# A change to a kernel

A Trainium2 kernel in raw Bass. Each change is traced through the code before it is run; then its result is given, and at the end why.

## The inputs

From the reference program:

~~~python
D_MODEL = 1024
BATCH = 1
SEQ = 1024
DEPTH = 1
HEAD_DIM = 64
N_SB_HEADS = 8
N_FOX_HEADS = 8
D_SB = N_SB_HEADS * HEAD_DIM
D_FOX = N_FOX_HEADS * HEAD_DIM
D_MIX = D_SB + D_FOX
D_IN = 3 * D_SB + 3 * D_FOX + D_MIX + N_FOX_HEADS
Q_BLOCK = 128
EPS = 1e-6
kernel_name = "hybrid_stickbreaking_fox_adaln"
_drawn_inputs = setup_inputs
def setup_inputs(seed: int = 0) -> dict:
    key = jax.random.key(seed)
    ks = jax.random.split(key, 12)
    x = jax.random.normal(ks[0], (BATCH, SEQ, D_MODEL), jnp.float32)
    c = jax.random.normal(ks[1], (BATCH, D_MODEL), jnp.float32)
    w_ada = jax.random.normal(ks[2], (DEPTH, D_MODEL, 3 * D_MODEL), jnp.float32) * (0.1 * D_MODEL ** -0.5)
    b_ada = jax.random.normal(ks[3], (DEPTH, 3 * D_MODEL), jnp.float32) * 0.02
    g_norm = 1.0 + 0.02 * jax.random.normal(ks[4], (DEPTH, D_MODEL), jnp.float32)
    w_in = jax.random.normal(ks[5], (DEPTH, D_MODEL, D_IN), jnp.float32) * (D_MODEL ** -0.5)
    b_f = (jnp.linspace(1.0, 6.0, N_FOX_HEADS, dtype=jnp.float32)[None, :]
           + 0.1 * jax.random.normal(ks[6], (DEPTH, N_FOX_HEADS), jnp.float32))
    g_grp = 1.0 + 0.02 * jax.random.normal(ks[7], (DEPTH, D_MIX), jnp.float32)
    w_out = jax.random.normal(ks[8], (DEPTH, D_MIX, D_MODEL), jnp.float32) * (D_MIX ** -0.5)
    g_final = 1.0 + 0.02 * jax.random.normal(ks[9], (D_MODEL,), jnp.float32)
    return {"x": x, "c": c, "w_ada": w_ada, "b_ada": b_ada, "g_norm": g_norm,
            "w_in": w_in, "b_f": b_f, "g_grp": g_grp, "w_out": w_out, "g_final": g_final}
def setup_inputs(seed=0):
    import zlib
    import numpy as np
    out = dict(_drawn_inputs(seed))
    spreads = {}
    factors = {'g_norm': 3.303, 'g_grp': 5.587, 'g_final': 2.848}
    for name, (base, spread) in spreads.items():
        noise = np.random.default_rng([zlib.crc32(name.encode()), seed]).standard_normal(out[name].shape)
        drawn = base * np.exp(spread * noise) if base else spread * noise
        out[name] = __import__('jax').numpy.asarray(drawn.astype(out[name].dtype))
    for name, factor in factors.items():
        out[name] = (out[name] * factor).astype(out[name].dtype)
    return out
~~~

## The kernel

This version passes the check below. Parts that the changes do not touch are left out, as marked.

~~~python
from contextlib import ExitStack
import numpy as np
import concourse.bass as bass
from concourse import mybir
def hybrid_trunk_kernel(nc, x, x_t, c, w_ada_t, const_cols, w_blocks, w_f, w_out, g_final, identity, out):
    fp32 = mybir.dt.float32
    fp32r = mybir.dt.float32r
    bf16 = mybir.dt.bfloat16
    ALU = mybir.AluOpType
    ACT = mybir.ActivationFunctionType
    P = 128
    SEQ, D = x.shape
    HD = 64
    DC = D // P
    TB = SEQ // P
    HALF = 512
    NHALF = SEQ // HALF
    N_TYPE = 512
    PAIRS = 2 * N_TYPE // P
    STEPS = 2 * TB
    UNITS = PAIRS * STEPS
# ... lines 22 to 44 left out
    N_FIRST = 4
    F_LO = 32
    units = [(p, kind, h) for h in range(NHALF) for p, kind in blocks[:N_FIRST]]
# ... lines 48 to 55 left out
    first_pieces = [(0, 0), (0, 1), (0, 2)]
    for d in range(3, DC):
        first_pieces += [(1, d - 3), (0, d)]
    first_pieces += [(1, d) for d in range(DC - 3, DC)]
    all_units = list(range(UNITS))
    S_PIECE = numbered([(g, j) for g in all_units for j in range(len(pieces(g)))])
    SB_PIECE = numbered([(g, j) for g in all_units if is_sb(g) for j in range(len(pieces(g)))])
    FX_PIECE = numbered([(g, j) for g in all_units if not is_sb(g) for j in range(len(pieces(g)))])
# ... lines 64 to 71 stand in the diff
    for g in all_units + [UNITS]:
        p, i = g // STEPS, g % STEPS
        if g < UNITS and i == V_STEPS[0] and p + 1 < PAIRS:
# ... lines 75 to 81 stand in the diff
    T_ITEM = numbered(t_items)
    T_HI = numbered([e for e in t_items if e[0] != "SS"])
    LO_UNITS = numbered([u for u in units if u[1] != "v"])
    LAST = PAIRS - 1
# ... lines 86 to 103 left out
    x_tiles = x.rearrange("(t p) d -> t p d", p=P)
# ... lines 105 to 108 left out
    with ctx:
        def sb(name, shape, dt=fp32):
            return ctx.enter_context(nc.sbuf_tensor(name, shape, dt))
        def sem(name):
            return ctx.enter_context(nc.semaphore(name))
        y_dram = nc.dram_tensor("y_scratch", (PAIRS, P, SEQ), fp32, kind="Internal").ap()
        y_split_dram = nc.dram_tensor("y_split_scratch", (PAIRS, P, 2, SEQ), fp32, kind="Internal").ap()
        w_split_dram = nc.dram_tensor("w_split_scratch", (NHALF, 2, P, DC, HALF), fp32, kind="Internal").ap()
        c_dram = nc.dram_tensor("forget_scratch", (8, SEQ), fp32, kind="Internal").ap()
# ... lines 118 to 124 stand in the diff
        w_lo = sb("w_lo", [P, 2, DC, P], fp32r)
        def sb_with_early(name, shape, early_shapes):
            base = (nc.sbuf_base + 31) // 32 * 32
            whole = sb(name, shape, fp32r)
            size = 4
            for n in shape[1:]:
                size *= n
            assert nc.sbuf_base == base + size
            early, at = [], base
            for i, early_shape in enumerate(early_shapes):
                early.append(nc.alloc_sbuf_tensor_at(f"{name}_early{i}", early_shape, fp32, offset=at))
# ... lines 136 to 141 stand in the diff
        pt_lo, (roots,) = sb_with_early("pt_lo", [P, TB, 2 * P], [[P, 2, HALF]])
        work = sb("work", [P, 9, SEQ])
        U = [work[:, 0, :], work[:, 1, :]]
        R = [work[:, 2, :], work[:, 3, :]]
        CUM = [work[:, 4, :], work[:, 5, :]]
# ... lines 147 to 152 stand in the diff
        ident = sb("ident", [P, P])
        ident_bf = sb("ident_bf", [P, P], bf16)
        mask_f = sb("mask_f", [P, 2, P])
        mask_bf = sb("mask_bf", [P, 2, P], bf16)
        ones_square = sb("ones", [P, P])
        ones = ones_square[:, 0:1]
        small = sb("small", [P, 192])
# ... lines 160 to 165 left out
        ss_x = small[:, 72:80]
        rms_v = small[:, 80:96]
# ... lines 168 to 170 left out
        ss_o = small[:, 144:160]
# ... lines 172 to 178 left out
        psum = ctx.enter_context(nc.psum_tensor("psum", [P, 8, 512], fp32))
        PROJ = [psum[:, i, :] for i in range(8)]
        SCORE = [psum[:, 2, :], psum[:, 3, :], psum[:, 4, :]]
        TRANS = [psum[:, 5, :], psum[:, 6, :]]
# ... lines 183 to 190 stand in the diff
        s_xscaled = sem("s_xscaled")
        s_wa = [sem(f"s_wa{i}") for i in range(9)]
# ... lines 193 to 202 left out
        s_hlo = sem("s_hlo")
# ... lines 204 to 214 left out
        s_plo = sem("s_plo")
# ... lines 216 to 227 left out
        s_t = sem("s_t")
        s_thi = sem("s_thi")
        s_tfree = sem("s_tfree")
        s_pv = sem("s_pv")
# ... lines 232 to 237 stand in the diff
        s_ylo = sem("s_ylo")
        s_grow = sem("s_grow")
# ... lines 240 to 248 left out
        s_ypl = [sem(f"s_ypl{i}") for i in range(PAIRS - 2)]
# ... lines 250 to 265 left out
        s_xr = [sem(f"s_xr{i}") for i in range(TB)]
        s_store = [sem(f"s_store{i}") for i in range(TB)]
# ... lines 268 to 274 stand in the diff
        def x_room(th, d):
            return x_late[:, d:d + 2, :] if th else work[:, d // 2, :].rearrange("p (a n) -> p a n", a=2)
        def raw_of(b):
            return (w_raw[:], w_early[:, 0], w_early[:, 1], w_f_raw[:])[b] if b < N_FIRST else w_raw[:]
# ... lines 279 to 300 left out
        SQUARES = U[0]
# ... lines 302 to 318 left out
        def _(sp):
# ... lines 320 to 332 left out
            def load_x(th, j):
                sp.dma_start(x_room(th, 2 * j),
                             x_t[th, 2 * j:2 * j + 2].rearrange("c p n -> p c n")).then_inc(s_x[4 * th + j], 16)
            for j in range(4):
                load_x(0, j)
            for n in range(2):
# ... lines 339 to 349 stand in the diff
                load_ada(n)
# ... lines 351 to 393 left out
            def load_x_again(n):
                if n == 0:
                    sp.wait_ge(s_ylo, Y_SPLIT[LAST - 1])
                    for slot in range(2):
# ... lines 398 to 404 stand in the diff
                    sp.wait_ge(s_zst[n - 5], 16)
                sp.dma_start(Z[n], x_tiles[sb_tiles[n]]).then_inc(s_xr[n], 16)
# ... lines 407 to 410 left out
            for g in range(UNITS):
# ... lines 412 to 447 left out
                if i == (3 if p else FORGET_AT + 2) and p % 2 == 0:
                    if p >= 2:
                        sp.wait_ge(s_logit, FX_PIECE[p * STEPS - 1, 1])
# ... lines 451 to 455 left out
            sp.wait_ge(s_logit, FX_PIECE[UNITS - 1, 1])
# ... lines 457 to 463 stand in the diff
            load_z(2)
# ... lines 465 to 469 left out
        def _(pool):
            nc.gpsimd.memset(mask_f[:], 0.0).then_inc(s_mask, 1)
            nc.gpsimd.memset(w_parts(N_FIRST - 1)[0].bitcast(fp32), 0.0).then_inc(s_fzero, 1)
# ... lines 473 to 532 left out
            def sb_probs(g):
                n = (g % TB + 1) * P
                pool.wait_ge(s_scan, SB_UNIT[g])
                nc.gpsimd.tensor_tensor(U[g % 2][:, 0:n - 1], U[g % 2][:, 0:n - 1], R[g % 2][:, 1:n],
                                        ALU.mult).then_inc(s_prob, 1)
            def fx_probs(g):
                n = (g % TB + 1) * P
                pool.wait_ge(s_inv, FX_UNIT[g])
                nc.gpsimd.tensor_scalar(U[g % 2][:, 0:n], U[g % 2][:, 0:n], row_inv[:, g % 2:g % 2 + 1], 1.0,
                                        ALU.mult, ALU.mult).then_inc(s_prob, 1)
            def gate_pair(p):
# ... lines 544 to 552 stand in the diff
            for g in range(UNITS):
                p, i = g // STEPS, g % STEPS
                if g + 1 < UNITS and not is_sb(g + 1):
                    fx_probs(g + 1)
                if g + 2 < UNITS and is_sb(g + 2):
# ... lines 558 to 565 stand in the diff
                before = (p, i - 1)
# ... lines 567 to 570 left out
                if (p, i) == (LAST - 1, STEPS - 2):
                    pool.wait_ge(s_score, S_PIECE[LAST * STEPS - 1, 1])
# ... lines 573 to 576 left out
                if p == LAST:
# ... lines 578 to 592 left out
                    if i == 12:
                        pool.wait_ge(s_score, S_PIECE[LAST * STEPS + TB - 1, 1])
                        load_y_parts(5)
            pool.wait_ge(s_pvd, GROUPS)
            pool.wait_ge(s_t, T_ITEM["T", UNITS - 1, 1])
            nc.gpsimd.tensor_tensor(SQUARES, O_T, O_T, ALU.mult).then_inc(s_sq, 1)
        @block.scalar
        def _(act):
            act.dma_start(ident[:], identity).then_inc(s_id, 16)
# ... lines 602 to 604 left out
            act.wait_ge(s_c, 16)
# ... lines 606 to 619 stand in the diff
            def roots_down(h):
                act.wait_ge(s_rdown, h + 1)
                nc.scalar.activation(roots[:, h, :], psum[:, ROOT_BANK[h], :], ACT.Copy).then_inc(s_rall, 1)
# ... lines 623 to 632 left out
            def h_piece(n):
                th, d = first_pieces[n]
# ... lines 635 to 637 left out
            def proj_out(u, first=True, second=True):
                p, kind, th = units[u]
# ... lines 640 to 654 left out
                if kind == "q":
                    nc.scalar.activation(stacks[0:HD, st, 0, 0, cols], bank[0:HD, :], ACT.Copy, scale=SCALE)
# ... lines 657 to 664 stand in the diff
                        act.wait_ge(s_wlo, len(blocks))
# ... lines 666 to 672 left out
            def scores_out(g):
                for j, (a, e) in enumerate(pieces(g)):
                    if is_sb(g):
# ... lines 676 to 678 left out
                        if j == 0 and g >= 2:
                            act.wait_ge(s_t, T_ITEM["T", g - 2, len(tgroups(g - 2)) - 1])
# ... lines 681 to 684 left out
                if not is_sb(g):
                    n = (g % TB + 1) * P
                    act.wait_ge(s_max, FX_UNIT[g])
                    nc.scalar.activation(U[g % 2][:, 0:n], U[g % 2][:, 0:n], ACT.Exp, bias=neg_max[:, g % 2:g % 2 + 1],
                                         accum_out=row_sum[:, g % 2:g % 2 + 1]).then_inc(s_exp, 1)
            def values_out(q):
                a = (q // (TB // 2)) % 2
                act.wait_ge(s_pv, q + 1)
                if q >= 2:
# ... lines 694 to 699 stand in the diff
                if (p, j) == (1, 0):
                    act.wait_ge(s_ada, 3 * DC)
                bank = TRANS[(n - 1) % 2].rearrange("p (b d) -> p b d", d=P)
                for a in range(2):
                    last = nc.scalar.activation(v_stack[:, p % 2, a, 4 * j:4 * j + 4, 0:HD],
                                                bank[:, :, a * HD:(a + 1) * HD], ACT.Copy)
                last.then_inc(s_thi, 1)
            def pt_out(g):
                for j, (a, e) in enumerate(tgroups(g)):
                    n = T_ITEM["T", g, j]
                    act.wait_ge(s_t, n)
# ... lines 711 to 718 left out
            def last_squares():
                assert D == 2 ** (2 * (D.bit_length() // 2))
                t = TB - 1
                for half, done, sums in ((0, s_finh, ss_x[:, t:t + 1]), (1, s_fin, ss_last)):
                    act.wait_ge(done, 1 if half == 0 else TB)
                    place = (t % 2) * D + half * HALF
                    nc.scalar.activation(pt_hi[:].rearrange("p a n -> p (a n)")[:, place:place + HALF],
                                         RES[t][:, half * HALF:(half + 1) * HALF], ACT.Square, scale=D ** -0.5,
                                         accum_out=sums).then_inc(s_fsq, 1)
# ... lines 728 to 730 left out
            def final_square(t):
                act.wait_ge(s_fin, t + 1)
                nc.scalar.activation(pt_hi[:].rearrange("p a n -> p (a n)")[:, (t % 2) * D:(t % 2 + 1) * D], RES[t],
                                     ACT.Square, accum_out=ss_x[:, t:t + 1]).then_inc(s_fsq, 1)
                act.wait_ge(s_rv, 5 + t)
# ... lines 736 to 752 stand in the diff
                proj_out(u)
            def forget_sums():
                act.wait_ge(s_plo, LO_UNITS[-1, "f", 1])
# ... lines 756 to 758 left out
                act.wait_ge(s_fa, 2)
# ... lines 760 to 778 stand in the diff
                if g == FORGET_AT:
                    forget_sums()
                scores_first = g + 2 < UNITS and is_sb(g + 2)
                if scores_first:
                    scores_out(g + 2)
                if i % 2 == 1 and u < len(units):
# ... lines 785 to 791 left out
            nc.scalar.activation(rms_s[:, TB:2 * TB], rms_v[:, TB:2 * TB], ACT.Sqrt).then_inc(s_rs, 1)
# ... lines 793 to 803 left out
        def _(dve):
            refined = [0]
            def inverse_root(y, v, s, t, number):
# ... lines 807 to 810 left out
                nc.vector.tensor_tensor(t, y, y, ALU.mult).then_inc(s_rn, 1)
                dve.wait_ge(s_rn, steps + 2)
                nc.vector.tensor_tensor(t, t, v, ALU.mult).then_inc(s_rn, 1)
                dve.wait_ge(s_rn, steps + 3)
                nc.vector.tensor_scalar(t, t, -0.5, 1.5, ALU.mult, ALU.add).then_inc(s_rn, 1)
                dve.wait_ge(s_rn, steps + 4)
                nc.vector.tensor_tensor(y, y, t, ALU.mult).then_inc(s_rn, 1)
                dve.wait_ge(s_rn, steps + 5)
                refined[0] += 5
# ... lines 820 to 832 stand in the diff
            nc.vector.memset(ss_o, 0.0).then_inc(s_ones, 1)
            dve.wait_ge(s_id, 16)
            nc.vector.tensor_copy(ident_bf[:], ident[:]).then_inc(s_maskb, 1)
# ... lines 836 to 838 left out
            nc.vector.tensor_tensor(CUM[0], CUM[0], CUM[1], ALU.mult).then_inc(s_cact, 1)
            dve.wait_ge(s_cact, 1)
            def ada_column(n):
# ... lines 842 to 844 left out
                nc.vector.tensor_tensor_reduce(out=stage, in0=stage, in1=CUM[0], scale=1.0, scalar=0.0,
                                               op0=ALU.mult, op1=ALU.add,
                                               accum_out=ada[:, col:col + 1]).then_inc(s_ada, 1)
            def norm_columns(d):
                dve.wait_ge(s_ada, 2 * d + 2)
                nc.vector.tensor_tensor(ada[:, d:d + 1], ada[:, d:d + 1], b_ada_sb[:, d:d + 1], ALU.add)
                nc.vector.scalar_tensor_tensor(out=a_cols[:, d:d + 1], in0=ada[:, DC + d:DC + d + 1],
                                               scalar=b_ada_sb[:, DC + d:DC + d + 1], in1=g_norm_sb[:, d:d + 1],
                                               op0=ALU.add, op1=ALU.mult).then_inc(s_acol, 1)
            dve.wait_ge(s_const, 16)
            nc.vector.tensor_scalar(b_ada_sb[:, DC:2 * DC], b_ada_sb[:, DC:2 * DC], 1.0, None,
                                    ALU.add).then_inc(s_b1, 1)
            dve.wait_ge(s_b1, 1)
# ... lines 858 to 863 stand in the diff
                nc.vector.scalar_tensor_tensor(out=spare[:, n % 2, :], in0=x_tile(th, d), scalar=a_cols[:, d:d + 1],
                                               in1=roots[:, th, :], op0=ALU.mult, op1=ALU.mult).then_inc(s_xscaled, 1)
            def h_lo_piece(n):
                th, d = first_pieces[n]
                dve.wait_ge(s_hhi, n + 1)
                cols = slice(th * HALF, (th + 1) * HALF)
                nc.vector.scalar_tensor_tensor(out=h_lo[:, d, cols], in0=spare[:, n % 2, :], scalar=ada[:, d:d + 1],
                                               in1=h_hi[:, d, cols].bitcast(fp32), op0=ALU.add,
                                               op1=ALU.subtract).then_inc(s_hlo, 1)
            def proj_out(u, first=True, second=True):
                p, kind, th = units[u]
# ... lines 875 to 879 left out
                if kind == "k":
                    for a in range(2):
                        if a == 0 and first or a == 1 and second:
# ... lines 883 to 886 left out
                            for half in range(2):
                                last = nc.vector.tensor_tensor(
# ... lines 889 to 896 left out
                if kind == "q":
                    for a in range(2):
                        last = nc.vector.scalar_tensor_tensor(
# ... lines 900 to 911 left out
            def scores_out(g):
# ... lines 913 to 926 left out
                for j, (a, e) in enumerate(pieces(g)):
                    dve.wait_ge(s_score, S_PIECE[g, j])
                    nc.vector.tensor_tensor_reduce(
                        out=U[slot][:, a:e], in0=SCORE[(S_PIECE[g, j] - 1) % 3][:, 0:e - a],
                        in1=CUM[unit(g)[1]][:, a:e], scale=1.0, scalar=LOWEST, op0=ALU.add, op1=ALU.max,
                        accum_out=row_max[:, 2 * slot + j:2 * slot + j + 1]).then_inc(s_logit, 1)
# ... lines 933 to 938 left out
            def values_out(q):
                a = (q // (TB // 2)) % 2
# ... lines 941 to 947 stand in the diff
                n = T_ITEM["V", p, j]
                dve.wait_ge(s_thi, T_HI["V", p, j])
                bank = TRANS[(n - 1) % 2].rearrange("p (b d) -> p b d", d=P)
                for a in range(2):
                    last = nc.vector.tensor_tensor(v_stack[:, p % 2, a, 4 * j:4 * j + 4, HD:P],
# ... lines 953 to 955 left out
                last.then_inc(s_tfree, 1)
# ... lines 957 to 963 stand in the diff
                                        ALU.add).then_inc(s_tfree, 1)
            def pt_out(g):
                for j, (a, e) in enumerate(tgroups(g)):
                    n = T_ITEM["T", g, j]
# ... lines 968 to 970 left out
                    nc.vector.tensor_tensor(pt_lo[:, a:e, q0:q0 + P], bank, pt_hi[:, a:e, q0:q0 + P].bitcast(fp32),
                                            ALU.subtract).then_inc(s_tfree, 1)
# ... lines 973 to 980 left out
            def forget_sums():
# ... lines 982 to 984 left out
                nc.vector.tensor_scalar(G_T[0:8, :], G_T[0:8, :], -1.0, bf_neg, ALU.mult, ALU.add).then_inc(s_f, 1)
# ... lines 986 to 989 left out
                nc.vector.tensor_tensor_scan(CUM[0][0:8, :], G_T[0:8, :], CUM[1][0:8, :], 0.0, ALU.add,
                                             ALU.add).then_inc(s_f, 1)
# ... lines 992 to 997 left out
            def columns(d):
# ... lines 999 to 1024 stand in the diff
                p, i = g // STEPS, g % STEPS
                if g + 1 < UNITS and not is_sb(g + 1):
                    inverse_sum(g + 1)
                u = 2 * N_FIRST + 8 * p + i // 2
# ... lines 1029 to 1039 left out
                if p == 0 and i == GATE_FROM + DC:
                    dve.wait_ge(s_ada, 3 * DC)
# ... lines 1042 to 1053 stand in the diff
                    forget_sums()
                if p == LAST and i == 1:
                    dve.wait_ge(s_y, LAST)
                    split_y(LAST - 1, G_T)
                if g + 2 < UNITS:
                    scores_out(g + 2)
                if i % 2 == 1 and u < len(units):
# ... lines 1061 to 1064 left out
            dve.wait_ge(s_pvd, GROUPS)
            dve.wait_ge(s_plo, LO_UNITS[LAST, "g", 1])
# ... lines 1067 to 1100 left out
            def final_norm(t):
# ... lines 1102 to 1104 left out
                for cols in [slice(0, D)] if t < TB - 1 else [slice(0, HALF), slice(HALF, D)]:
                    nc.vector.scalar_tensor_tensor(out=RES[t][:, cols], in0=RES[t][:, cols],
                                                   scalar=row_inv[:, slot:slot + 1], in1=CUM[1][:, cols],
                                                   op0=ALU.mult, op1=ALU.mult).then_inc(s_done, 1)
# ... lines 1109 to 1114 left out
                if t >= 1:
                    final_norm(t - 1)
# ... lines 1117 to 1133 stand in the diff
                cols = slice(th * HALF, (th + 1) * HALF)
                pe.wait_ge(s_hhi, n + 1)
                if (th, d) == (1, 0):
                    pe.wait_ge(s_rall, 2)
                last = None
                for b in range(N_FIRST):
                    u = N_FIRST * th + b
# ... lines 1141 to 1156 left out
            def proj(u, first, last_chunk):
                p, kind, th = units[u]
                b = block_no[p, kind]
                bank = PROJ[proj_bank(u)]
                cols = slice(th * HALF, (th + 1) * HALF)
                if first == 0:
                    pe.wait_ge(s_wlo, b + 1)
                    earlier = [v for v in range(u) if proj_bank(v) == proj_bank(u)]
                    if earlier:
                        before = units[earlier[-1]]
                        if before[1] == "v":
                            pe.wait_ge(s_phi, earlier[-1] + 1)
                        else:
                            pe.wait_ge(s_plo, LO_UNITS[before])
                for c_ in range(first, last_chunk):
                    hi, lo = (w[:, c_, :] for w in w_parts(b))
                    nc.tensor.matmul(bank, hi, h_hi[:, c_, cols], start=(c_ == 0), stop=False)
                    nc.tensor.matmul(bank, hi, h_lo[:, c_, cols], start=False, stop=False)
                    last = nc.tensor.matmul(bank, lo, h_hi[:, c_, cols], start=False, stop=(c_ == DC - 1))
                if last_chunk == DC:
                    last.then_inc(s_proj, 1)
            def scores(g):
# ... lines 1179 to 1186 left out
                for j, (c0, c1) in enumerate(pieces(g)):
# ... lines 1188 to 1197 left out
                    last = nc.tensor.matmul(bank[:, 0:c1 - c0], q, stacks[:, p % 2, a, 2, c0:c1], start=False,
                                            stop=not diagonal)
                    if diagonal:
                        last = nc.tensor.matmul(bank[:, c1 - c0 - P:c1 - c0], ident_bf[:],
                                                mask_bf[:, 0 if is_sb(g) else 1, :], start=False, stop=True)
                    last.then_inc(s_score, 1)
            def next_bank(item):
                n = T_ITEM[item]
                if n > 2:
                    pe.wait_ge(s_tfree, n - 2)
                return TRANS[(n - 1) % 2]
# ... lines 1209 to 1215 stand in the diff
                                               VT[:, (4 * j + k) * P:(4 * j + k + 1) * P], ident[:])
# ... lines 1217 to 1222 stand in the diff
                        last = nc.tensor.transpose(bank[:, (k - a) * P:(k - a + 1) * P],
# ... lines 1224 to 1232 stand in the diff
            def values(q):
                p, a, qb = unit(2 * q)
                g = 2 * q + 1
                pe.wait_ge(s_tfree, T_ITEM["T", g, len(tgroups(g)) - 1])
                if q == 0:
                    pe.wait_ge(s_phi, unit_no[0, "v", 1] + 1)
                if q >= 1:
                    pe.wait_ge(s_pvd, q)
                for k in range(qb + 2):
                    c0 = 0 if k <= qb else P
                    for n, src in enumerate((pt_hi, pt_lo)):
                        last = nc.tensor.matmul(OUT[:, c0:2 * P], v_stack[:, p % 2, a, k, :], src[:, k, c0:2 * P],
                                                start=(k == 0 and n == 0), stop=(k == qb + 1 and n == 1))
                last.then_inc(s_pv, 1)
            def out_products(bank, kind, t, half, pairs):
                for j in pairs:
# ... lines 1249 to 1252 left out
                    for k, (y_, w_) in enumerate(((yh, h_hi), (yh, h_lo), (yl, h_hi))):
                        last = nc.tensor.matmul(psum[:, bank, :], y_, w_[:, m, cols], start=(j == 0 and k == 0),
# ... lines 1255 to 1270 left out
            def fx_part(t, pairs):
# ... lines 1272 to 1281 left out
                if pairs[-1] == PAIRS // 2 - 1 and t == 0:
                    pe.wait_ge(s_ylo, Y_SPLIT[LAST])
                for half in range(2):
                    last = out_products(2 * (t % 4) + half, 1, t, half, pairs)
                    if t == TB - 1 and half == 0:
                        last.then_inc(s_oph, 1)
# ... lines 1288 to 1299 stand in the diff
            scores(0)
            scores(1)
            transpose_v(0, 0)
# ... lines 1303 to 1309 stand in the diff
                        sb_part(n)
                if i == V_STEPS[0] and p + 1 < PAIRS:
# ... lines 1312 to 1314 left out
                if g + 2 < UNITS:
# ... lines 1316 to 1324 stand in the diff
            fx_part(1, range(PAIRS // 2 - 1))
            sum_squares(LAST)
            for t in range(2):
                fx_part(t, [PAIRS // 2 - 1])
            pe.wait_ge(s_tfree, T_ITEM["SS", LAST, 0])
            for t in range(2, TB):
                fx_part(t, range(PAIRS // 2))
def kernel(x, c, w_ada, b_ada, g_norm, w_in, b_f, g_grp, w_out, g_final):
    import concourse.bacc as bacc
    from concourse.bass_utils import run_bass_kernel_spmd
    def columns(v):
        return np.ascontiguousarray(np.asarray(v).reshape(-1, 128).T)
# ... lines 1337 to 1347 left out
    arrays = {
# ... lines 1349 to 1355 left out
        "in_w_out": np.ascontiguousarray(np.asarray(w_out)[0]),
# ... lines 1357 to 1363 stand in the diff
    hybrid_trunk_kernel(nc, *args, out)
    got = run_bass_kernel_spmd(nc, [arrays], core_ids=[0])
    return got.results[0]["out_x"].reshape(batch, seq, d)
~~~

## The check

Each version is built for the chip and then run in the instruction-level simulator with its race detector on. The run must end, and the outputs must be finite and agree with the reference within bounds. A version can fail by a data race, a semaphore race, a deadlock, NaN or inf, wrong values, a read of memory that it has not written, or a refusal by the build. The simulator fills memory that was never written with NaN and refuses most reads of bytes that still belong to an earlier tile.

## Change 1, to the kernel above

~~~diff
--- before.py
+++ after.py
@@ -64,8 +64,9 @@
     SB_UNIT = numbered([g for g in all_units if is_sb(g)])
     FX_UNIT = numbered([g for g in all_units if not is_sb(g)])
     piece_list = list(S_PIECE)
-    def squares_step(p):
-        return 3 if p == PAIRS - 1 else 5
+    SUMS_AT = 4
+    def squares_added(p):
+        return max(0, p - 1)
     FORGET_AT = 9
     V_STEPS = [STEPS - 2, 2]
     t_items = [("V", 0, 0)]
@@ -75,7 +76,9 @@
             t_items.append(("V", p + 1, 0))
         if g < UNITS and i == V_STEPS[1]:
             t_items.append(("V", p, 1))
-        if g == UNITS or p >= 1 and i == squares_step(p):
+        if g < UNITS and (p, i) == (PAIRS - 1, SUMS_AT):
+            t_items += [("SS", p - 2, 0), ("SS", p - 1, 0)]
+        if g == UNITS:
             t_items.append(("SS", p - 1, 0))
         if g < UNITS:
             t_items += [("T", g, j) for j in range(len(tgroups(g)))]
@@ -118,7 +121,6 @@
         sb_dram = nc.dram_tensor("sb_out_scratch", (TB, P, D), fp32, kind="Internal").ap()
         gate_dram = nc.dram_tensor("gate_scratch", (1, D), fp32, kind="Internal").ap()
         h_hi = sb("h_hi", [P, DC, SEQ], fp32r)
-        h_lo = sb("h_lo", [P, DC, SEQ], fp32r)
         w_raw = sb("w_raw", [P, DC, P])
         w_f_raw = sb("w_f_raw", [P, DC, 8])
         w_hi = sb("w_hi", [P, 2, DC, P], fp32r)
@@ -136,6 +138,7 @@
                 at += 4 * int(np.prod(early_shape[1:]))
             assert at <= nc.sbuf_base
             return whole, early
+        h_lo, (_, x_rows) = sb_with_early("h_lo", [P, DC, SEQ], [[P, DC // 2, SEQ], [P, DC // 2, SEQ]])
         stacks, (w_early, ada_early) = sb_with_early("stacks", [P, 2, 2, 3, SEQ], [[P, 2, DC, P], [P, 3, SEQ]])
         v_stack, (x_late,) = sb_with_early("v_stack", [P, 2, 2, TB, P], [[P, DC, HALF]])
         pt_hi, (x_sq, root_diag) = sb_with_early("pt_hi", [P, TB, 2 * P], [[P, 2, HALF], [P, 2, HALF]])
@@ -147,6 +150,7 @@
         VT = work[:, 6, :]
         O_T = work[:, 7, :]
         G_T = work[:, 8, :]
+        sq_sum = sb("sq_sum", [P, 2, SEQ])
         spare = sb("spare", [P, 2, HALF])
         gate_half = spare[:, 0, :]
         o_shift = spare[:, 1, :].rearrange("p (s n) -> p s n", s=2)
@@ -183,8 +187,11 @@
         OUT = psum[:, 7, :]
         s_const = sem("s_const")
         s_x = [sem(f"s_x{i}") for i in range(TB)]
+        s_xrow = [sem(f"s_xrow{i}") for i in range(4)]
         s_xsq = sem("s_xsq")
+        s_xadd = sem("s_xadd")
         s_xsum = sem("s_xsum")
+        s_ssx = sem("s_ssx")
         s_diag = sem("s_diag")
         s_rdown = sem("s_rdown")
         s_rall = sem("s_rall")
@@ -232,6 +239,7 @@
         s_pvs = sem("s_pvs")
         s_pvd = sem("s_pvd")
         s_y = sem("s_y")
+        s_sqa = sem("s_sqa")
         s_sq = sem("s_sq")
         s_yst = sem("s_yst")
         s_yhi = sem("s_yhi")
@@ -268,7 +276,7 @@
         block = ctx.enter_context(nc.Block())
         def proj_bank(u):
             return (2, 3, 4, 5, 0, 1, 7, 6)[u] if u < 2 * N_FIRST else u % 2
-        SUM_BANK = (0, 7)
+        SUM_BANK = 0
         ROOT_BANK = (1, 6)
         def x_tile(th, d):
             return x_late[:, d, :] if th else work[:, d // 2, (d % 2) * HALF:(d % 2 + 1) * HALF]
@@ -339,11 +347,13 @@
                 load_ada(n)
             sp.dma_start(w_early[:, 0], w_block(0, "k")).then_inc(s_wearly[0], 16)
             sp.dma_start(w_early[:, 1], w_block(0, "v")).then_inc(s_wearly[1], 16)
-            for n in range(2, 4):
+            for t in range(4):
+                sp.dma_start(x_rows[:, t, :], x_tiles[4 + t]).then_inc(s_xrow[t], 16)
+            for n in range(2, 6):
                 load_ada(n)
             for j in range(4):
                 load_x(1, j)
-            for n in range(4, 2 * DC):
+            for n in range(6, 2 * DC):
                 load_ada(n)
             load_w(N_FIRST)
             for n in range(2 * DC, 2 * DC + LATE_SLOTS):
@@ -398,7 +408,7 @@
                         sp.wait_ge(s_jst[slot], 16 * len(range(slot, len(jobs), 2)))
                     sp.wait_ge(s_prob, LAST * STEPS)
                 if n == 3:
-                    sp.wait_ge(s_tfree, T_ITEM["SS", LAST - 1, 0])
+                    sp.wait_ge(s_sq, squares_added(LAST - 1))
                 if n == 4:
                     sp.wait_ge(s_logit, FX_PIECE[LAST * STEPS + TB - 1, 1])
                 if n >= 5:
@@ -457,7 +467,7 @@
             sp.dma_start(CUM[1], g_final[0:1, :].partition_broadcast(P)).then_inc(s_row, 16)
             sp.wait_ge(s_t, T_ITEM["T", UNITS - 1, 1])
             load_z(0)
-            sp.wait_ge(s_sq, PAIRS)
+            sp.wait_ge(s_sq, squares_added(LAST))
             sp.wait_ge(s_y, PAIRS)
             load_z(1)
             sp.wait_ge(s_t, T_ITEM["SS", LAST, 0])
@@ -544,9 +554,9 @@
                 pool.wait_ge(s_pvd, (p + 1) * STEPS // 2)
                 pool.wait_ge(s_plo, LO_UNITS[p, "g", 1])
                 nc.gpsimd.tensor_tensor(G_T, G_T, O_T, ALU.mult).then_inc(s_y, 1)
-            def square_pair(p):
-                pool.wait_ge(s_t, T_ITEM["V", p + 1, 1])
-                nc.gpsimd.tensor_tensor(VT, O_T, O_T, ALU.mult).then_inc(s_sq, 1)
+            def add_squares(p):
+                pool.wait_ge(s_sqa, p + 1)
+                nc.gpsimd.tensor_tensor(sq_sum[:, p % 2, :], sq_sum[:, p % 2, :], VT, ALU.add).then_inc(s_sq, 1)
             split_w(N_FIRST)
             sb_probs(0)
             sb_probs(1)
@@ -558,8 +568,8 @@
                     sb_probs(g + 2)
                 if i == 0 and p >= 1:
                     gate_pair(p - 1)
-                if i == 1 and p >= 1:
-                    square_pair(p - 1)
+                if i == 3 and p >= 3:
+                    add_squares(p - 1)
                 b = N_FIRST + 4 * p + i // 4 + 1
                 if i % 4 == 0 and b < len(blocks):
                     split_w(b)
@@ -606,14 +616,17 @@
             nc.scalar.activation(CUM[1], CUM[0], ACT.Sigmoid).then_inc(s_csig, 1)
             act.wait_ge(s_ones, 1)
             nc.scalar.activation(root_first, ones, ACT.Sqrt)
-            def x_squares(th):
+            def x_squares():
                 for d in range(DC):
-                    n = th * DC + d
                     if d % 2 == 0:
-                        act.wait_ge(s_x[n // 2], 16)
-                    if n >= 2:
-                        act.wait_ge(s_xsum, n - 1)
-                    nc.scalar.activation(x_sq[:, n % 2, :], x_tile(th, d), ACT.Square).then_inc(s_xsq, 1)
+                        act.wait_ge(s_x[d // 2], 16)
+                    if d >= 2:
+                        act.wait_ge(s_xadd, max(1, d - 2))
+                    nc.scalar.activation(x_sq[:, d % 2, :], x_tile(0, d), ACT.Square).then_inc(s_xsq, 1)
+            def row_squares(t):
+                act.wait_ge(s_xrow[t], 16)
+                nc.scalar.activation(x_rows[:, t, :], x_rows[:, t, :], ACT.Square,
+                                     accum_out=ss_x[:, 4 + t:5 + t]).then_inc(s_ssx, 1)
             def x_roots(h):
                 act.wait_ge(s_rv, h + 1)
                 nc.scalar.activation(rms_s[:, 4 * h:4 * h + 4], rms_v[:, 4 * h:4 * h + 4], ACT.Sqrt).then_inc(s_rs, 1)
@@ -657,8 +670,8 @@
                     nc.scalar.activation(stacks[0:HD, st, 1, 0, cols], bank[HD:P, :], ACT.Copy,
                                          scale=SCALE).then_inc(s_phi, 1)
                 elif kind == "v":
-                    if p >= 2:
-                        act.wait_ge(s_tfree, T_ITEM["SS", p - 2, 0])
+                    if p >= 4:
+                        act.wait_ge(s_sq, squares_added(p - 2))
                     nc.scalar.activation(VT[:, cols], bank, ACT.Copy).then_inc(s_phi, 1)
                 elif kind == "g":
                     if p == LAST:
@@ -694,6 +707,9 @@
                     act.wait_ge(s_pvd, q - 1)
                 nc.scalar.activation(o_shift[a * HD:(a + 1) * HD, q % 2, :], OUT[HD:P, 0:2 * P],
                                      ACT.Copy).then_inc(s_pvs, 1)
+            def square_pair(p):
+                act.wait_ge(s_pvd, (p + 1) * STEPS // 2)
+                nc.scalar.activation(VT if p >= 2 else sq_sum[:, p, :], O_T, ACT.Square).then_inc(s_sqa, 1)
             def vt_out(p, j):
                 n = T_ITEM["V", p, j]
                 act.wait_ge(s_t, n)
@@ -736,17 +752,21 @@
                 nc.scalar.activation(row_sum[:, t % 2:t % 2 + 1], row_max[:, t % 2:t % 2 + 1],
                                      ACT.Sqrt).then_inc(s_rs, 1)
             split_first_w(0)
-            x_squares(0)
+            x_squares()
             split_first_w(1)
             x_roots(0)
             split_first_w(2)
+            row_squares(0)
+            row_squares(1)
             roots_down(0)
             split_first_w(3)
             for n in range(2 * DC):
-                if first_pieces[n] == (0, 2):
-                    x_squares(1)
+                if n == 1:
+                    row_squares(2)
+                    row_squares(3)
+                if n == 2:
+                    x_roots(1)
                 if first_pieces[n] == (1, 0):
-                    x_roots(1)
                     roots_down(1)
                 h_piece(n)
             for u in range(N_FIRST):
@@ -760,19 +780,21 @@
                 nc.scalar.activation(CUM[1][0:8, :], CUM[1][0:8, :], ACT.Ln, bias=1.0).then_inc(s_fa, 1)
             scores_out(0)
             scores_out(1)
-            for u in range(N_FIRST, 2 * N_FIRST):
+            for u in (4, 7, 5, 6):
                 proj_out(u)
             vt_out(0, 0)
             for g in range(UNITS):
                 p, i = g // STEPS, g % STEPS
                 u = 2 * N_FIRST + 8 * p + i // 2
-                if p == LAST and i == squares_step(p) + 1:
+                if p == LAST and i == SUMS_AT + 1:
                     act.wait_ge(s_rv, 3)
                     nc.scalar.activation(rms_s[:, 0:TB], rms_v[:, 0:TB], ACT.Sqrt).then_inc(s_rs, 1)
                 if i == V_STEPS[0] and p + 1 < PAIRS:
                     vt_out(p + 1, 0)
                 if i == V_STEPS[1]:
                     vt_out(p, 1)
+                    if p >= 1:
+                        square_pair(p - 1)
                 if g % 2 == 0 and g >= 2:
                     values_out(g // 2 - 1)
                 pt_out(g)
@@ -820,13 +842,17 @@
             def mean_square(v, ss, n):
                 nc.vector.tensor_scalar(v, ss, 1.0 / n, EPS, ALU.mult, ALU.add).then_inc(s_rv, 1)
             def x_roots(h):
-                dve.wait_ge(s_xsum, DC * (h + 1))
-                mean_square(rms_v[:, 4 * h:4 * h + 4], psum[:, SUM_BANK[h], 0:4], D)
+                if h == 0:
+                    dve.wait_ge(s_xsum, 1)
+                    mean_square(rms_v[:, 0:4], psum[:, SUM_BANK, 0:4], D)
+                else:
+                    dve.wait_ge(s_ssx, 4)
+                    mean_square(rms_v[:, 4:8], ss_x[:, 4:8], D)
                 dve.wait_ge(s_rv, h + 1)
                 inverse_root(rms_y[:, 4 * h:4 * h + 4], rms_v[:, 4 * h:4 * h + 4], rms_s[:, 4 * h:4 * h + 4],
                              rms_t[:, 4 * h:4 * h + 4], h + 1)
                 for t in range(4):
-                    last = nc.vector.tensor_scalar(root_diag[:, h, t * P:(t + 1) * P], ident[:],
+                    last = nc.vector.tensor_scalar(root_diag[:, 1 - h, t * P:(t + 1) * P], ident[:],
                                                    rms_y[:, 4 * h + t:4 * h + t + 1], None, ALU.mult)
                 last.then_inc(s_diag, 1)
             nc.vector.memset(ones_square[:], 1.0).then_inc(s_ones, 1)
@@ -858,6 +884,7 @@
             def scale_x(n):
                 th, d = first_pieces[n]
                 dve.wait_ge(s_rall, th + 1)
+                dve.wait_ge(s_x[4 * th + d // 2], 16)
                 dve.wait_ge(s_acol, d + 1)
                 if n >= 2:
                     dve.wait_ge(s_hlo, n - 1)
@@ -941,7 +968,8 @@
                 qb = (2 * q) % TB
                 dve.wait_ge(s_pvs, q + 1)
                 if q % (STEPS // 2) == 0 and q > 0:
-                    dve.wait_ge(s_sq, q // (STEPS // 2))
+                    dve.wait_ge(s_sqa, q // (STEPS // 2))
+                    dve.wait_ge(s_y, q // (STEPS // 2))
                 nc.vector.tensor_tensor(O_T[a * HD:(a + 1) * HD, qb * P:(qb + 2) * P], OUT[0:HD, 0:2 * P],
                                         o_shift[a * HD:(a + 1) * HD, q % 2, :], ALU.add).then_inc(s_pvd, 1)
             def vt_out(p, j):
@@ -957,7 +985,7 @@
             def squares_out(p):
                 n = T_ITEM["SS", p, 0]
                 dve.wait_ge(s_t, n)
-                if p >= 2:
+                if p == LAST:
                     dve.wait_ge(s_tfree, T_ITEM["SS", p - 2, 0])
                 cols = slice((p % 2) * TB, (p % 2 + 1) * TB)
                 nc.vector.tensor_tensor(ss_o[:, cols], TRANS[(n - 1) % 2][:, 0:TB], ss_o[:, cols],
@@ -999,26 +1027,29 @@
                 ada_column(2 * d)
                 ada_column(2 * d + 1)
                 norm_columns(d)
+            for d in range(1, DC):
+                dve.wait_ge(s_xsq, d + 1)
+                if d >= 2:
+                    dve.wait_ge(s_xadd, d - 1)
+                nc.vector.tensor_tensor(root_diag[:, 0, :], x_sq[:, 0, :] if d == 1 else root_diag[:, 0, :],
+                                        x_sq[:, d % 2, :], ALU.add).then_inc(s_xadd, 1)
+            columns(0)
             x_roots(0)
-            columns(0)
+            columns(1)
             scale_x(0)
-            columns(1)
-            h_lo_piece(0)
-            scale_x(1)
-            columns(2)
-            h_lo_piece(1)
-            for n in range(2, 2 * DC):
-                if first_pieces[n] == (1, 0):
+            for n in range(2 * DC):
+                if n + 1 < 2 * DC:
+                    scale_x(n + 1)
+                h_lo_piece(n)
+                if n == 0:
                     x_roots(1)
-                scale_x(n)
-                if first_pieces[n][0] == 0 and first_pieces[n][1] + 1 < DC:
-                    columns(first_pieces[n][1] + 1)
-                h_lo_piece(n)
+                if n + 2 < 2 * DC and first_pieces[n + 2][0] == 0:
+                    columns(first_pieces[n + 2][1])
             for u in (0, 1, 3):
                 proj_out(u)
             scores_out(0)
             scores_out(1)
-            for u in (4, 5, 7):
+            for u in (4, 7, 5):
                 proj_out(u)
             vt_out(0, 0)
             for g in range(UNITS):
@@ -1042,12 +1073,12 @@
                     nc.vector.scalar_tensor_tensor(out=a_cols[:], in0=ada[:, 2 * DC:3 * DC], scalar=1.0,
                                                    in1=b_ada_sb[:, 2 * DC:3 * DC], op0=ALU.add,
                                                    op1=ALU.add).then_inc(s_gate, 1)
-                if p >= 1 and i == squares_step(p):
+                if p == LAST and i == SUMS_AT:
+                    squares_out(p - 2)
                     squares_out(p - 1)
-                    if p == LAST:
-                        dve.wait_ge(s_tfree, T_ITEM["SS", LAST - 1, 0])
-                        mean_square(rms_v[:, 0:TB], ss_o[:, 0:TB], N_TYPE)
-                if p == LAST and i == squares_step(p) + 1:
+                    dve.wait_ge(s_tfree, T_ITEM["SS", LAST - 1, 0])
+                    mean_square(rms_v[:, 0:TB], ss_o[:, 0:TB], N_TYPE)
+                if p == LAST and i == SUMS_AT + 1:
                     inverse_root(rms_y[:, 0:TB], rms_v[:, 0:TB], rms_s[:, 0:TB], rms_t[:, 0:TB], 3)
                 pt_out(g)
                 if g == FORGET_AT:
@@ -1117,17 +1148,15 @@
         @block.tensor
         def _(pe):
             pe.wait_ge(s_id, 16)
-            def sum_x_squares(th):
-                for d in range(DC):
-                    pe.wait_ge(s_xsq, th * DC + d + 1)
-                    for t in range(4):
-                        last = nc.tensor.matmul(psum[:, SUM_BANK[th], t:t + 1],
-                                                x_sq[:, d % 2, t * P:(t + 1) * P], ones,
-                                                start=(d == 0 and t == 0), stop=(d == DC - 1 and t == 3))
-                    last.then_inc(s_xsum, 1)
+            def sum_x_squares():
+                pe.wait_ge(s_xadd, DC - 1)
+                for t in range(4):
+                    last = nc.tensor.matmul(psum[:, SUM_BANK, t:t + 1], root_diag[:, 0, t * P:(t + 1) * P], ones,
+                                            start=True, stop=True)
+                last.then_inc(s_xsum, 1)
             def spread_roots(th):
                 pe.wait_ge(s_diag, th + 1)
-                nc.tensor.matmul(psum[:, ROOT_BANK[th], :], ones_square[:], root_diag[:, th, :], start=True,
+                nc.tensor.matmul(psum[:, ROOT_BANK[th], :], ones_square[:], root_diag[:, 1 - th, :], start=True,
                                  stop=True).then_inc(s_rdown, 1)
             def first_piece(n):
                 th, d = first_pieces[n]
@@ -1209,7 +1238,7 @@
             def transpose_v(p, j):
                 pe.wait_ge(s_phi, unit_no[p, "v", j] + 1)
                 if (p, j) == (0, 0):
-                    pe.wait_ge(s_plo, LO_UNITS[-1, "f", 1])
+                    pe.wait_ge(s_plo, LO_UNITS[-1, "f", 0])
                 bank = next_bank(("V", p, j))
                 for k in range(4):
                     last = nc.tensor.transpose(bank[:, k * P:(k + 1) * P],
@@ -1217,6 +1246,8 @@
                 last.then_inc(s_t, 1)
             def transpose_probs(g):
                 pe.wait_ge(s_prob, g + 1)
+                if g == 0:
+                    pe.wait_ge(s_plo, LO_UNITS[-1, "f", 1])
                 for j, (a, e) in enumerate(tgroups(g)):
                     bank = next_bank(("T", g, j))
                     for k in range(a, e):
@@ -1224,9 +1255,9 @@
                                                    U[g % 2][:, k * P:(k + 1) * P], ident[:])
                     last.then_inc(s_t, 1)
             def sum_squares(p):
-                pe.wait_ge(s_sq, p + 1)
+                pe.wait_ge(s_sq, squares_added(p))
                 bank = next_bank(("SS", p, 0))
-                squares = SQUARES if p == LAST else VT
+                squares = SQUARES if p == LAST else sq_sum[:, p % 2, :]
                 for t in range(TB):
                     last = nc.tensor.matmul(bank[:, t:t + 1], squares[:, t * P:(t + 1) * P], ones, start=True, stop=True)
                 last.then_inc(s_t, 1)
@@ -1288,12 +1319,10 @@
                 if pairs[-1] == PAIRS // 2 - 1:
                     last.then_inc(s_op, 1)
             pe.wait_ge(s_ones, 1)
-            sum_x_squares(0)
+            sum_x_squares()
             spread_roots(0)
             for n in range(2 * DC):
-                if first_pieces[n] == (0, 2):
-                    sum_x_squares(1)
-                if first_pieces[n] == (1, 0):
+                if n == 2:
                     spread_roots(1)
                 first_piece(n)
             pe.wait_ge(s_maskb, 2)
@@ -1303,7 +1332,7 @@
             for g in range(UNITS):
                 p, i = g // STEPS, g % STEPS
                 u = 2 * N_FIRST + 8 * p + i // 2
-                if u < len(units) and (p + 1 < PAIRS or i < 4):
+                if 0 < g and u < len(units) and (p + 1 < PAIRS or i < 4):
                     proj(u, (i % 2) * DC // 2, (i % 2 + 1) * DC // 2)
                 if p == LAST:
                     for n in SB_AT.get(i, ()):
@@ -1316,9 +1345,12 @@
                     scores(g + 2)
                 if g % 2 == 0 and g >= 2:
                     values(g // 2 - 1)
-                if p >= 1 and i == squares_step(p):
+                if (p, i) == (LAST, SUMS_AT):
+                    sum_squares(p - 2)
                     sum_squares(p - 1)
                 transpose_probs(g)
+                if g == 0:
+                    proj(u, 0, DC // 2)
             fx_part(0, range(PAIRS // 2 - 1))
             values(GROUPS - 1)
             pe.wait_ge(s_logit, FX_PIECE[UNITS - 1, 1])
@@ -1357,7 +1389,7 @@
         "in_g_final": np.ascontiguousarray(np.asarray(g_final).reshape(1, -1)),
         "in_identity": np.eye(128, dtype=np.float32),
     }
-    nc = bacc.Bacc("TRN2", target_bir_lowering=False, num_devices=1)
+    nc = bacc.Bacc("TRN2", target_bir_lowering=False, num_devices=1, dynamic_dma_scratch_size=4096)
     args = [nc.dram_tensor(n, a.shape, mybir.dt.from_np(a.dtype), kind="ExternalInput").ap()
             for n, a in arrays.items()]
     out = nc.dram_tensor("out_x", (seq, d), mybir.dt.float32, kind="ExternalOutput").ap()
~~~

### Trace

1. Hunks in order.
   - `squares_step` gives way to `SUMS_AT = 4` and `squares_added(p)`. `t_items` keeps SS only for pairs 5 and 6 at (7,4) and pair 7 at the end.
   - `h_lo` moves into `sb_with_early`, with `x_rows` over its upper half. `sq_sum` is new.
   - New semaphores are `s_xrow`, `s_xadd`, `s_ssx` and `s_sqa`. `SUM_BANK` becomes 0.
   - SP loads `x_rows` and reorders the ada loads. Waits for Z 3 and Z 1 change.
   - Pool: `add_squares` at i=3 for p>=3.
   - ACT: `x_squares`, `row_squares`, `square_pair`, the v wait, `x_roots(1)` placement, and unit order (4,7,5,6).
   - DVE: adds of squares, `x_roots`, `root_diag` slots swapped, `scale_x`, the `values_out` wait, the startup loop, unit order (4,7,5), and `squares_out`.
   - PE: `sum_x_squares`, `spread_roots`, waits on f, `proj(8)` moved after `transpose_probs(0)`, and two sums at (7,4).
   - Build: DMA scratch is 4096.

2. Space. PAIRS=8, STEPS=16, LAST=7. The printed tensors in bytes per partition:
   - h_hi and h_lo 65536; w_raw 4096; w_f_raw 256; w_hi and w_lo 16384.
   - stacks 49152; v_stack 16384; pt_hi and pt_lo 16384; work 36864.
   - spare 4096; ident, masks, ones and small 3584.

   That is 212736, against about 212,800 before. With `sq_sum` it is 220928, against about 225,100 if the parameter sets the carveout, so about 4,200 remain. `x_rows` takes bytes 16384 to 32768 of `h_lo`, inside it. Whether a Pool DMA outgrows a 4 KiB ring is not visible, since the body of `load_y_parts` is left out.

3. First-half squares. Can ACT overwrite a slot of `x_sq` before it is added? Add k (d=k) reads slot k%2, and the first add also reads slot 0. ACT d=2 waits `s_xadd`>=1, d=3 waits 1, d=4 waits 2 (the add that read slot 0 at d=2), d=7 waits 5. Each wait covers the slot's last reader. DVE waits `s_xadd` d-1 before its own read-modify-write. PE waits 7 adds. The four one-column matmuls with start=True share bank 0; the Trainium skill's PSUM page says start clears bits and not data, so finished columns survive.

4. Slots of `root_diag`. Slot 0 holds the sum, and h=0 writes slot 1. For h=1 slot 0 is overwritten only after DVE passed `s_xsum`>=1, when PE had read it. `spread_roots` uses 1-th, which matches.

5. Second-half rows. `row_squares(t)` waits `s_xrow[t]`, and the accumulators go to `ss_x[:, 4:8]`. Does an accumulator add to old contents? `row_sum` is reused by every fox unit with no clear in sight, so it overwrites. `x_roots(1)` waits `s_ssx`>=4. The first `h_lo` write with d>=4 comes after that on DVE, so no live byte of `x_rows` is lost. Token 512+128t+partition maps to `rms_y[:, 4+t]`, the right column of `roots[:, 1]`.

6. Deadlock at startup.
   - DVE: columns(0), x_roots(0), columns(1), scale_x(0), then n=0: scale_x(1), h_lo(0), x_roots(1).
   - `s_ssx`=4 comes from ACT before h_piece(1). ACT h_piece(1) needs xscaled 2, already issued. ACT then runs `x_roots(1)` on `s_rv`>=2, which DVE gave.
   - PE issues spread_roots(1) before first_piece(2), and needs diag 2. ACT `roots_down(1)` precedes h_piece(3). DVE scale_x(3) then gets rall 2.
   - Columns: scale_x(2) has columns(2) from n=0, and scale_x(4) (0,3) has columns(3) from n=2. Middle pieces follow the same lead of one, and the last `scale_x(15)` uses columns long done.
   - SP reaches load_x(1) after `load_ada(5)`. Even with two stage slots that needs `s_ada`>=4, which is columns(1). The chain closes.
   - For `spare`, scale_x(n+1) waits `s_hlo`>=n, so piece n-1 has left its slot.

7. Banks at startup. Sum bank 0 and root banks 1 and 6 are next written by second-half pieces (0,1,7,6). PE waits `s_rall`>=2 before (1,0), after DVE's read and ACT's two copies.

8. Reordered units. The banks and `F_LO` suggest units 4=q, 5=k, 6=v, 7=f. `s_phi` is waited as unit number plus one, so f must count too. New ACT counts are u4→5, u7→6, u5→7, u6→8. Can `transpose_v(0, 1)`, waiting 7, run before VT's second half exists? It stands at g=2. Earlier, T(1) is item 3 and waits `s_tfree`>=1, from DVE `vt_out(0,0)`, from ACT `vt_out(0,0)` after u6. It is ordered, and `values(0)` is too.

9. DVE order 4,7,5. Does DVE u5 read k before ACT's u5? Its own wait is left out. If every unit waits `s_phi`>=u+1, u7 waits 8, which means all four, and u5 is safe. If f had no such wait, 6 could be met by u7 alone. This stays the weakest unseen line. The two halves of f at rows 0 and 32 suggest that DVE combines ACT's copy, which would make the wait necessary.

10. `s_plo` counts: u4→4, u7→5, u5→6. A wait of 5 for k,1 can pass early. Its printed user is proj(9) on bank 1, first issued at g=2, and PE already waited `LO_UNITS[-1, "f", 1]`=6 in `transpose_probs(0)`. Scores 0, 1 and 2 touch only the first half. V(0,0) uses bank 5, last held by f,0, and waits for it. T(0) uses bank 6 and waits for f,1. `proj(8)` needs count 4 on bank 0, already met.

11. Squares pipeline. ACT `square_pair(p)` runs at (p+1,2) after `vt_out(p+1,1)`, so V transposes have left VT. `s_pvd`>=(p+1)*8 comes from DVE at step 0. Pairs 0 and 1 fill `sq_sum`; 2 to 6 go through VT, and Pool adds at i=3. The `s_sq` counts are pair 2→1, 5→4, 6→5, final squares→6, and `squares_added` gives 1, 4, 5, 6.

12. VT reuse. v of pair 4 waits `s_sq`>=1 and pair 7 waits 4; each means the previous squares were added. Pairs 2 and 3 have no squares in VT before them. Successive Pool adds to one half of `sq_sum`: add(4) waits `s_sqa`>=5, and ACT reached it only after v of pair 5 waited `s_sq`>=2. Thus add(2) has completed, and 3→5 and 4→6 are alike. Z 3 waits 5, the last VT reader.

13. O_T reuse. DVE overwrites it after `s_sqa` and `s_y` for the pair, covering ACT's and Pool's reads. Z 1 waits 6 and `s_y` 8. All closed.

14. Sums at (7,4). The order SS5, SS6, T agrees on PE, DVE and `t_items`. SS6 needs the item before SS5 free, which DVE did in the previous step. Even columns come from SS6. Odd ones are SS5 plus SS7, guarded by `if p == LAST`. Pool's add at i=3 needs nothing from step 4. The roots finish one step later than before; the users of `rms_y` near `SB_AT` are left out, so no claim is made there.

15. Weighing. Every printed chain closes. The riskiest new access is DVE's read of ACT's k after the 4,7,5 order, closed only by a left-out `s_phi` wait; next come the 4 KiB scratch and the later `rms_y`. Among visible accesses the reuse of VT is tightest, closed by `act.wait_ge(s_sq, squares_added(p - 2))`. The forecast is a pass, and a data race would be the likeliest miss.

Verdict before the run: it passes the check (chance of passing: 80 in 100).

### Result

The version passed the check. It also gave the right result on a Trainium2 chip.

## Why change 1 passed

A near version failed with a data race:

~~~text
RaceCondition: Single-core race (core 0)
READ(v_stack_early0_53) without proper synchronization with prior op WRITE(v_stack_early0_53) that updates s_x4 to 16, but this READ only waited on s_x4 >= 0. The prior op is SDMA packets on HWDGE queue of SP (qSPDynamicHW) engines 0,1,2,3,4,5,6,7,8,9,10,11,12,13,14,15 (#17 on engine 0).
Prior Instruction I-77 :  SP DMACopy out=[dt.float32@v_stack_early0_53_set:[[4096, 128], [512, 2], [1, 512]]] in=[dt.float32@in_x_t_set+524288:[[512, 128], [65536, 2], [1, 512]]] queue=qSPDynamicHW mode=Copy oob_is_err=True cce_op=AluOpType.bypass single_packet=False ant_dge_precooked=True  update:S[s_x4]+=16
[cut]
~~~

From that version to this one:

~~~diff
--- before.py
+++ after.py
@@ -885,4 +885,5 @@
                 th, d = first_pieces[n]
                 dve.wait_ge(s_rall, th + 1)
+                dve.wait_ge(s_x[4 * th + d // 2], 16)
                 dve.wait_ge(s_acol, d + 1)
                 if n >= 2:
~~~

The weak place is DVE's read of the second half of `x`. `load_x(1, j)` fills `x_late`, an early view of `v_stack`, and raises `s_x[4 + j]`. Before the change ACT ran `x_squares(1)`, which waited on those four semaphores. DVE reached `x_tile(1, d)` only after `s_rall` 2, which came out of those squares, so the loads were ordered through the root.

The change takes the second-half squares from `x_rows`, under `s_xrow`. Now `roots_down(1)` and `s_rall` 2 say nothing about `x_late`. The line that replaces the lost order is in `scale_x`: `dve.wait_ge(s_x[4 * th + d // 2], 16)`. The index is right: transfer j carries chunks 2j and 2j+1, so (1, 0) waits on `s_x[4]` and (1, 7) on `s_x[7]`.

The near version lacks only that line. Its message names I-77, the write of `v_stack_early0_53` that raises `s_x4` to 16, and a read that waited on `s_x4 >= 0`. The reader is not named; likely it is `scale_x(3)`, piece (1, 0).

The deciding rule is in the Trainium skill's DMA page: only the full completion count shows that the data has landed. The message applies it. The near version on a chip: not run.

The trace in hindsight. No step decided this case: step 6 mentions `load_x(1)` only for deadlock, and nothing asks what DVE's read of `x_late` waits for. The removed `x_squares(1)` waits on `s_x[4]` to `s_x[7]` were never listed.

Step 15 says "The riskiest new access is DVE's read of ACT's k". The exposed one is the read of `x_tile(1, d)`, closed by the added `s_x` wait.

The other counts hold on recount: 212736, 220928 and about 4,200 bytes, five Pool adds, `s_sq` 6 at the end. Step 9 rests on a left-out `s_phi` wait, step 2 on an unseen Pool ring use, step 14 on left-out users of `rms_y`. The pass settles those three doubts for the checker, and the chip run gave the right result.

To carry over. When a change computes a statistic from a second copy of an input, list the DMA waits of the removed code and check that every remaining reader of the first copy still waits for its load's full count.
